# A change to a kernel

A Trainium2 kernel in raw Bass. Each change is traced through the code before it is run; then its result is given, and at the end why.

## The inputs

From the reference program:

~~~python
D_MODEL = 1024
BATCH = 1
SEQ = 1024
DEPTH = 1
DEC_BATCH = 8
DEC_SEQ = 8
PAST_LEN = 8192
PAGE_SIZE = 128
RW_HEAD = 64
RW_HEADS = D_MODEL // 128
RW_DIM = RW_HEADS * RW_HEAD
RW_DECAY_LORA = 64
RW_A_LORA = 64
RW_GATE_LORA = 128
RW_LN_EPS = 64e-5
RW_COLS = 3 * RW_DIM + RW_DECAY_LORA + RW_A_LORA + RW_GATE_LORA
SSM_DIM = D_MODEL
SSM_HEAD = 64
SSM_HEADS = SSM_DIM // SSM_HEAD
SSM_GROUPS = 2
SSM_STATE = 128
SSM_CONV = 4
SSM_CHUNK = 128
SSM_CONV_DIM = SSM_DIM + 2 * SSM_GROUPS * SSM_STATE
SSM_COLS = SSM_DIM + SSM_CONV_DIM + SSM_HEADS
GATE_COLS = 2 * D_MODEL
IN_COLS = RW_COLS + SSM_COLS + GATE_COLS
PEER_HEADS = 8
PEER_NKEYS = 128
PEER_EXPERTS = PEER_NKEYS * PEER_NKEYS
PEER_TOPK = 16
PEER_DKEY = 256
PEER_BLOCK = 128
NORM_EPS = 1e-6
kernel_name = 'rwkv7_mamba2_peer_hybrid_step'
~~~

The reference program's inputs, by name, type and shape:

~~~text
x_prompt: float32 [1, 1024, 1024]
x_sample: float32 [8, 8, 1024]
c_prompt: float32 [1, 1024]
c_sample: float32 [8, 1024]
state_shift: float32 [1, 8, 1024]
state_wkv: float32 [1, 8, 8, 64, 64]
state_conv: float32 [1, 8, 3, 1536]
state_ssm: float32 [1, 8, 16, 64, 128]
w_ada: float32 [1, 1024, 6144]
b_ada: float32 [1, 6144]
norm1_g: float32 [1, 1024]
w_in: float32 [1, 1024, 6416]
rw_mu: float32 [1, 1792]
rw_w0: float32 [1, 512]
rw_w2: float32 [1, 64, 512]
rw_a0: float32 [1, 512]
rw_a2: float32 [1, 64, 512]
rw_g2: float32 [1, 128, 512]
rw_k_k: float32 [1, 512]
rw_k_a: float32 [1, 512]
rw_r_k: float32 [1, 8, 64]
rw_ln_w: float32 [1, 512]
rw_ln_b: float32 [1, 512]
ssm_conv_w: float32 [1, 4, 1536]
ssm_conv_b: float32 [1, 1536]
ssm_dt_bias: float32 [1, 16]
ssm_A_log: float32 [1, 16]
ssm_D: float32 [1, 16]
ssm_norm_w: float32 [1, 1024]
w_pa: float32 [1, 512, 1024]
w_pb: float32 [1, 1024, 1024]
w_out: float32 [1, 1024, 1024]
norm2_g: float32 [1, 1024]
peer_wq: float32 [1, 1024, 2048]
peer_keys: float32 [1, 8, 2, 128, 128]
peer_u: float32 [1, 16384, 1024]
peer_v: float32 [1, 16384, 1024]
final_g: float32 [1024]
w_ada_f: float32 [1024, 2048]
b_ada_f: float32 [2048]
~~~

## The kernel

This version passes the check below. Parts that the changes do not touch are left out, as marked.

~~~python
from contextlib import ExitStack
import numpy as np
import concourse.bass as bass
from concourse import mybir
F32 = mybir.dt.float32
F32R = mybir.dt.float32r
I32 = mybir.dt.int32
U32 = mybir.dt.uint32
ALU = mybir.AluOpType
ACT = mybir.ActivationFunctionType
AX = mybir.AxisListType
P = 128
D = 1024
KC = D // P
# ... lines 15 to 36 left out
PH, NK, TOPK = 8, 128, 16
# ... lines 38 to 49 left out
ROW = 4 * P + D
ROW_V = 2 * P
ROW_RUNS = ((0, ROW_V + D), (P, ROW_V + D), (ROW_V, ROW_V + D + P), (ROW_V, ROW))
# ... lines 53 to 60 left out
class Progress:
    def __init__(self, sem, *steps, lead=1):
        self.sem, self.steps, self.n, self.lead = sem, list(steps), len(steps), lead
        assert len(set(steps)) == len(steps), steps
        self.next = 0
    def inc(self, step):
        assert self.steps[self.next % self.n] == step, (self.steps[self.next % self.n], step)
        self.next += 1
        return self.sem, 1
# ... lines 70 to 73 left out
    def now(self, step, r):
        return r * self.n + (self.n * self.lead + self.steps.index(step) + 1)
    def before(self, step, r):
# ... lines 77 to 81 left out
def col_tile(q, rows=COL_TILE):
# ... lines 83 to 91 left out
        self.nc, self.ctx, self.io, self.sems, self.old = nc, ctx, io, [], []
    def sem(self, name):
        self.sems.append(self.nc.alloc_semaphore(name=name))
        return self.sems[-1]
# ... lines 96 to 101 left out
    def twin(self, name, shape, at=None):
# ... lines 103 to 109 left out
def scale_gain(k, at, g, tiles=slice(0, 8)):
# ... lines 111 to 114 left out
def phase_start(k, pj, low_at):
    nc, io = k.nc, k.io
    NSMP = NSEQ * DSEQ
    xh, xl = pj.xh, pj.xl
    with ExitStack() as ctx:
        sb = lambda n, s, dt=F32: ctx.enter_context(nc.sbuf_tensor(n, s, dt))
# ... lines 121 to 165 left out
        with nc.Block() as block:
            @block.sync
            def _(sp):
                def weights(g):
# ... lines 170 to 263 left out
            def _(pe):
                def group(g):
                    pe.wait_ge(s_w[g % 2], 16 * (g // 2 + 1))
                    if g >= 2:
                        pe.wait_ge(s_row, g - 1)
                    for j in range(0, KC, COL_TILES):
                        for q in range(COL_TILES):
                            mm = nc.tensor.matmul(ps[g % 2][col_tile(q), :], k.cT[:, j + q, :], w[g % 2][:, j + q, :],
                                                  start=j == 0, stop=j == KC - COL_TILES)
                    mm.then_inc(s_mm, 1)
                def turn(g):
                    pe.wait_ge(s_row, g + 1)
                    if g >= 2:
                        pe.wait_ge(s_mod, g - 1)
                    for m in range(4):
                        mm = nc.tensor.matmul(pst[g % 2][:, m * NCOND:(m + 1) * NCOND], row[g % 2][:, m * P:(m + 1) * P],
                                              k.fold[:, 0:NCOND], start=True, stop=True)
                    mm.then_inc(s_turn, 1)
# ... lines 282 to 319 left out
            def _(dve):
# ... lines 321 to 350 left out
                def low(kc):
# ... lines 352 to 387 left out
def token_shift(dve, out, ext, mu, sub_done, wait_sub):
    for o, e in zip(out, ext):
        for ov, (prev, cur) in zip(token_views(o), predecessor_views(e)):
            last = dve.tensor_tensor(ov, prev, cur, ALU.subtract)
    last.then_inc(*sub_done)
    wait_sub()
    for o, e, m in zip(out, ext, mu):
        for ov, (_, cur) in zip(token_views(o), predecessor_views(e)):
            last = dve.scalar_tensor_tensor(out=ov, in0=ov, scalar=m, in1=cur, op0=ALU.mult, op1=ALU.add)
# ... lines 397 to 409 left out
        self.whole, self.size, self.at = whole, size, 0
# ... lines 411 to 419 left out
class Projection:
# ... lines 421 to 423 left out
        sb = lambda n, s, dt=F32: ctx.enter_context(nc.sbuf_tensor(n, s, dt))
        self.w = [sb(f"in_w{i}", [P, KC, P]) for i in range(2)]
        self.wh, self.wl = ([sb(f"in_w_{n}{i}", [P, KC, P], F32R) for i in range(2)] for n in ("high", "low"))
# ... lines 427 to 435 left out
        self.s_st = [k.sem(f"in_stored{i}") for i in range(2)]
# ... lines 437 to 439 left out
    def stored(self, eng, t):
# ... lines 441 to 450 left out
    def products(self, wh, wl, cols, parity, parts, blocks=range(KC), passes=(0, 1, 2), last=2):
# ... lines 452 to 482 left out
        io = self.k.io
# ... lines 484 to 508 left out
def phase_inputs(k, pj):
    nc, io = k.nc, k.io
    with ExitStack() as ctx:
# ... lines 512 to 524 left out
        rows = c_.take(SH, 3, T)
# ... lines 526 to 529 left out
        linv, lprev, cs, kk, rn, t1, kp, gate = (r_.take(P, T) for n in range(8))
# ... lines 531 to 552 left out
        s_st = k.sem("rwp_stored")
        s_rkeep = k.sem("rwp_keep_step")
        s_lora = k.sem("rwp_lora_step")
        PE = Progress(k.sem("rwp_pe"), "gate", "zw", "za", "norm", "bonus")
# ... lines 557 to 564 left out
        with nc.Block() as block:
# ... lines 566 to 642 left out
                            pe.wait_ge(AC.sem, AC.now("gate", r))
# ... lines 644 to 658 left out
            def _(act):
# ... lines 660 to 722 left out
                def turn(r, last):
# ... lines 724 to 730 left out
                    act.wait_ge(PE.sem, PE.now("gate", r))
# ... lines 732 to 751 left out
                    act.wait_ge(AC.sem, AC.now("gate", r))
# ... lines 753 to 873 left out
def make_masks(k, pool, s):
    g = k.nc.gpsimd
    n = [0]
    def stage(ops):
# ... lines 878 to 926 left out
        sb = lambda n, s: ctx.enter_context(k.nc.sbuf_tensor(f"{tag}_{n}{h}", s, F32))
# ... lines 928 to 935 left out
    nc, PE, AC, DV, h = k.nc, b.PE, b.AC, b.DV, ch.h
# ... lines 937 to 944 left out
    for p_, rows in heads:
# ... lines 946 to 952 left out
        for p_, rows in heads:
# ... lines 954 to 962 left out
        for p_, rows in heads:
# ... lines 964 to 968 left out
        for p_, rows in heads:
# ... lines 970 to 976 left out
    nc, PE, AC, h = k.nc, b.PE, b.AC, ch.h
# ... lines 978 to 987 left out
    v, PE, DV, h = k.nc.vector, b.PE, b.DV, ch.h
# ... lines 989 to 1026 left out
        sb = lambda n, s: ctx.enter_context(k.nc.sbuf_tensor(f"{tag}_{n}", s, F32))
# ... lines 1028 to 1033 left out
        self.PE = Progress(k.sem(f"{tag}_pe"), *in_turn_steps(chunks, ["mt", "tok"], [["mx"], ["xmx"]], levels), *each(after_pe))
# ... lines 1035 to 1039 left out
        after = lambda *steps: [f"{s}_0" for s in steps]
        self.PE = Progress(k.sem("rws_pe"), *in_turn_steps((0,), ["mt", "tok"], [["mx"], ["xmx"]], levels),
                           *after("rhs", "u", "y", "s"))
# ... lines 1043 to 1051 left out
        self.k, self.in5, self.S = k, right("in", [P, 5, NPAIR, CL]), right("state", [P, NSEQ, NPAIR, CL])
        self.s_in = k.sem("rws_loaded")
    def load(self, eng):
        io = self.k.io
# ... lines 1056 to 1062 left out
        self.rows = [right(f"rows{i}", [SH, 3, SL]) for i in range(2)]
# ... lines 1064 to 1071 left out
        rows = self.k.io["ssd_rows"]
# ... lines 1073 to 1078 left out
def phase_rw_prompt(k, rws, ssd):
    nc, io = k.nc, k.io
    BANK_Y, BANK_S, BANK_MOD = 0, 1, 2
    with ExitStack() as ctx:
        b = RwBuffers(k, ctx, "rwc", LEVELS, (0, 1), [], [], [], sets=2)
        PE, AC, DV = b.PE, b.AC, b.DV
# ... lines 1085 to 1088 left out
        sb = lambda n, s: ctx.enter_context(nc.sbuf_tensor(f"rwc_{n}", s, F32))
        in5 = [k.first_chunk] + [sb(f"in{i}", [P, 5, NPAIR, CL]) for i in range(1, 4)]
        S = sb("state", [P, NPAIR, CL])
# ... lines 1092 to 1108 left out
        R = NCH // 2
# ... lines 1110 to 1381 left out
                    def add(p_):
                        dve.wait_ge(s_pair, p_ + 1)
                        v.tensor_tensor(St[:, :, p_, :], b.ps[:, SBANK[p_], :].rearrange("p (s t) -> p s t", s=NSEQ),
                                        St[:, :, p_, :], ALU.add).then_inc(s_pair_add, 1)
# ... lines 1386 to 1420 left out
class HeadTiles:
    def __init__(self, k, center, ps):
        nc, at = k.nc, k.nc.sbuf_base
        over = lambda n, i: nc.alloc_sbuf_tensor_at(f"po_{n}", [P, T], dtype=F32, offset=at + 4 * T * i)
        self.k, self.at, self.center, self.ps = k, at, center, ps
        self.gate, self.bonus, self.square = over("gate0", 0), over("bonus0", 1), over("rw_square", 2)
# ... lines 1427 to 1430 left out
    def load_gates(self, eng, p_, gate, bonus):
        io = self.k.io
        eng.dma_start(gate[:, :], io["rw_gate"][p_]).then_inc(self.k.s_rw_in[p_ % 2], 16)
        eng.dma_start(bonus[:, :], io["rw_bonus"][p_]).then_inc(self.k.s_rw_in[p_ % 2], 16)
def phase_ssd_prompt(k, ssd, smp, oa, ob, d, z, S, ht):
    nc, io = k.nc, k.io
    with ExitStack() as ctx:
        sb = lambda n, s: ctx.enter_context(nc.sbuf_tensor(f"sp_{n}", s, F32))
        two = lambda n, s: [sb(f"{n}{i}", s) for i in range(2)]
        inx, rows, csb, s_x, s_in = ssd.inx, ssd.rows, ssd.csb, ssd.s_x, ssd.s_in
# ... lines 1441 to 1467 left out
        with nc.Block() as block:
# ... lines 1469 to 1596 left out
            def _(dve):
                v = nc.vector
                def front(c):
# ... lines 1600 to 1611 left out
                    for g in range(SG):
                        hh = slice(8 * g, 8 * g + 8)
                        last = v.tensor_tensor(ce[h][:, hh, :], ce[h][:, hh, :], bc(inx[c % 3][:, 10 + g:11 + g, :], [P, 8, SL]), ALU.mult)
                    last.then_inc(*DF.inc("ce"))
                    dve.wait_ge(AF.sem, AF.done("dec", c))
                    for g in range(SG):
                        hh = slice(8 * g, 8 * g + 8)
                        last = v.tensor_tensor(w[h][:, hh, :], w[h][:, hh, :], bc(cb[h][:, g:g + 1, :], [P, 8, SL]), ALU.mult)
                    last.then_inc(*DF.inc("w"))
                def back(c):
                    h = c % 2
                    dve.wait_ge(PB.sem, PB.done("y", c))
                    for i in range(KC):
                        last = v.scalar_tensor_tensor(out=ob[:, i, tok(c)], in0=inx[c % 3][:, i, :], scalar=d[:, i:i + 1], in1=yv[:, i, :],
# ... lines 1626 to 1629 left out
                    for g in range(SG):
                        sv = S[:, 8 * g:8 * g + 8, :]
                        last = v.tensor_tensor(sv, sv, ps[:, 3 + g, :].rearrange("p (h m) -> p h m", h=8), ALU.add)
# ... lines 1633 to 1642 left out
    (_, zp), (_, zs) = predecessor_views(k.io["proj"][Z0 + i])
# ... lines 1644 to 1654 left out
        self.inx, self.rows = k.lasting("ss_in", [P, NXBC, L]), k.lasting("ss_rows", [SH, 3, L])
# ... lines 1656 to 1659 left out
        io = self.k.io
# ... lines 1661 to 1693 left out
def phase_ssd_samples_and_post(k, smp, oa, ob, d, z, S_prompt, mw, ht, ms):
    nc, io = k.nc, k.io
    L = NSEQ * DSEQ
    GT = KC // SG
    GH = SH // SG
# ... lines 1699 to 1703 left out
    with ExitStack() as ctx:
        sb = lambda n, s: ctx.enter_context(nc.sbuf_tensor(f"ss_{n}", s, F32))
        inx, rows, csb = smp.inx, smp.rows, smp.csb
        ht.room(ctx)
        gate, bonus = ([first, sb(f"{n}1", [P, T])] for n, first in (("gate", ht.gate), ("bonus", ht.bonus)))
        assert NPAIR == 4
        S = sb("state", [P, NSEQ, SH, SD])
# ... lines 1711 to 1760 left out
        PE = Progress(k.sem("ss_pe"), "col", "bc", "x", "y", "sums")
# ... lines 1762 to 1769 left out
        with nc.Block() as block:
            @block.sync
            def _(sp):
                def load_gates(p_):
                    h = p_ % 2
                    if p_ >= 2:
                        sp.wait_ge(s_gate, p_ - 1)
                    ht.load_gates(sp, p_, gate[h], bonus[h])
# ... lines 1778 to 1811 left out
            def _(pe):
# ... lines 1813 to 1851 left out
                def heads_inside():
                    at(DV, "w")
                    for pair, out in enumerate(outs):
                        group = halves()[2 * pair // GH]
# ... lines 1856 to 2091 left out
def phase_merge(k, oa, ob, x1, rounded, rstd, mw, ms):
    nc, io = k.nc, k.io
    oa_r, ob_r, x1_r, xa_r = rounded
    as_f = lambda ap: ap.bitcast(F32)
    with ExitStack() as ctx:
        sb = lambda n, s, dt=F32: ctx.enter_context(nc.sbuf_tensor(f"mg_{n}", s, dt))
        def both(n, s):
            return sb(n, s), k.twin(f"mg_{n}_rounded", s)
# ... lines 2100 to 2140 left out
        PE = Progress(k.sem("mg_pe"), "a", "b")
# ... lines 2142 to 2149 left out
        with nc.Block() as block:
# ... lines 2151 to 2164 left out
                        sp.wait_ge(DV.sem, DV.done("sum", m - 2))
# ... lines 2166 to 2175 left out
                sp.wait_ge(DV.sem, DV.done("sum", KC - 1))
# ... lines 2177 to 2188 left out
            def _(pool):
                def low(out, raw, high, number):
# ... lines 2191 to 2200 left out
            def _(pe):
                def out_product(m):
                    out = pf[m % 2]
                    for kc in range(KC):
                        if m == 0:
                            pe.wait_ge(s_ml, kc + 1)
                        high, low = merged_high[kc], merged_r[:, kc, :]
# ... lines 2208 to 2266 left out
            def _(act):
                copy = lambda out, in_: nc.scalar.activation(out, in_, ACT.Copy)
# ... lines 2269 to 2277 left out
                def gates(m):
# ... lines 2279 to 2298 left out
                    act.wait_ge(DV.sem, DV.done("sum", kc))
# ... lines 2300 to 2338 left out
                    v.tensor_tensor(merged[:, m, :], ga[h][:, :], gb[h][:, :], ALU.add).then_inc(*DV.inc("sum"))
# ... lines 2340 to 2365 left out
    (xp, xs), (yp, ys), (_, ts) = token_views(x), token_views(y), token_views(tmp)
# ... lines 2367 to 2372 left out
GTILES = 4
TG = GTILES * P
TD = T - TG
# ... lines 2376 to 2378 left out
def phase_scores(k, early, x1, rstd, xg, xd, val, idx):
    nc, io = k.nc, k.io
    NQ = 2 * PH
    with ExitStack() as ctx:
        sb = lambda n, s: ctx.enter_context(nc.sbuf_tensor(f"sc_{n}", s, F32))
        w, wh, wl = early.u, early.uh, early.ul
# ... lines 2385 to 2409 left out
        with nc.Block() as block:
# ... lines 2411 to 2481 left out
                        pe.wait_ge(early.GE.sem, early.GE.now("all", g - 2))
                    early.group(pe, g, g)
            @block.scalar
            def _(act):
# ... lines 2486 to 2498 left out
                def high(kc):
# ... lines 2500 to 2541 left out
            def _(dve):
# ... lines 2543 to 2554 left out
                def low(kc):
                    b = k.mod[:, SH2 + kc, 0:1]
                    for name, x, to, of in parts:
                        dve.wait_ge(NH.sem, NH.done(name, kc))
                        high = x[0][:, kc, to].bitcast(F32)
# ... lines 2560 to 2603 left out
NPAIRS = NK // 2
TB = 64
NTB = TD // TB
BATCH = 4
WEIGHT_PIECES = 4
SPREAD_GROUPS = 6
# ... lines 2610 to 2619 left out
class EarlyGroups:
# ... lines 2621 to 2624 left out
        self.k, self.count = k, count
        self.s_u = [k.sem(f"eg_u{i}_loaded") for i in range(2)]
        self.s_st = [k.sem(f"eg_act{i}_stored") for i in range(2)]
# ... lines 2628 to 2630 left out
        self.UL = Progress(k.sem("eg_u_low"), "all")
    def shared_buffers(self, ctx):
        sb = lambda n, dt=F32: ctx.enter_context(self.k.nc.sbuf_tensor(f"eg_{n}", [P, KC, P], dt))
# ... lines 2634 to 2640 left out
        sb = lambda n, s, dt=F32: ctx.enter_context(self.k.nc.sbuf_tensor(f"eg_{n}", s, dt))
# ... lines 2642 to 2650 left out
    def banks(self, ctx, tag, count=RING):
# ... lines 2652 to 2662 left out
            sp.wait_ge(self.UL.sem, self.UL.now("all", g))
            self.load(sp, g + 2, par)
    def store(self, sp, g, par):
        sp.wait_ge(self.GE.sem, self.GE.now("all", g))
# ... lines 2667 to 2669 left out
    def all_stored(self, sp):
        for i in range(2):
            sp.wait_ge(self.s_st[i], 32 * (self.count // 2) + 32)
# ... lines 2673 to 2682 left out
    def pair(self, par, number):
        return self.RING // 2 * number + par // 2
    def high(self, act, g, par, number):
# ... lines 2686 to 2688 left out
    def low(self, pool, g, par):
        if self.exists(g):
            pool.wait_ge(self.UH.sem, self.UH.now("all", g))
# ... lines 2692 to 2695 left out
        pe.wait_ge(self.UL.sem, self.UL.now("all", g))
        pe.wait_ge(self.GE.sem, self.GE.earlier("all", self.depth, g))
        at = self.part(g, par)
# ... lines 2699 to 2702 left out
    def group(self, pe, g, par):
        for _ in self.products(pe, g, par):
            pass
    def gelu(self, act, g, par, number):
        act.wait_ge(self.PU.sem, self.PU.now("all", g))
        act.wait_ge(self.s_st[par % 2], 32 * self.pair(par, number) + 32)
        self.k.nc.scalar.activation(self.out[par % 2][:, :], self.ps[par][:, :], ACT.Gelu).then_inc(*self.GE.inc("all"))
# ... lines 2710 to 2712 left out
def phase_topk(k, early, val, idx, selT, where, gates):
# ... lines 2714 to 2716 left out
    with ExitStack() as ctx:
        sb = lambda n, s, dt=F32: ctx.enter_context(nc.sbuf_tensor(f"tk_{n}", s, dt))
# ... lines 2719 to 2736 left out
        PE = Progress(k.sem("tk_pe"), "turned")
# ... lines 2738 to 2742 left out
        def select(v, j, jj, slot, n, DV, done, done_before):
# ... lines 2744 to 2784 left out
            for side in range(2):
# ... lines 2786 to 2788 left out
                for h in range(PH):
                    e_ = eq[r, TOPK * h:TOPK * h + TOPK, :]
                    last = v.tensor_tensor(e_, e_, bc(idh[:, h, side, :].unsqueeze(1), [n, TOPK, TOPK]), ALU.mult)
# ... lines 2792 to 2803 left out
            v.tensor_reduce(ssum[r, :], prob[r, :, :], AX.X, ALU.add).then_inc(*DV.inc("sum"))
# ... lines 2805 to 2807 left out
            gate = out[r, 2, :] if dense else gates[:, bass.ds(jj, 1), :].rearrange("p a k -> p (a k)")
# ... lines 2809 to 2874 left out
                        pe.wait_ge(DV.sem, DV.now("gate", jj))
# ... lines 2876 to 2899 left out
def phase_spread(k, early, selT):
    nc, io = k.nc, k.io
# ... lines 2902 to 2905 left out
    SG_ = SPREAD_GROUPS
    FILL = SG_ * 3 * KC // NB
    NHOT = NTB * NB
    PIECES = WEIGHT_PIECES
    HALF = BATCH // 2
    LOW, HIGH = 2, 3
    with ExitStack() as ctx:
        sb = lambda n, s, dt=F32: ctx.enter_context(nc.sbuf_tensor(f"wt_{n}", s, dt))
# ... lines 2914 to 2917 left out
        stages = sb("stage", [P, 2, NK, TB])
        stage = [stages[:, 1], stages[:, 0]]
        iota = ctx.enter_context(nc.psum_tensor("wt_iota_ps", [P, NK], F32))
        ps = ctx.enter_context(nc.psum_tensor("wt_ps", [P, BANKS, BATCH, 2, NK], F32))
        early.banks(ctx, "wte", 2)
        EACH, ERING = 2 * SG_, early.RING
        assert EACH % ERING == 0
        s_io = k.sem("wt_iota_step")
# ... lines 2926 to 2931 stand in the diff
        OH = Progress(k.sem("wt_onehots"), *[s for pair in zip(hots, batches) for s in pair])
        GA = Progress(k.sem("wt_gated"), *batches)
        PE = Progress(k.sem("wt_matmul"), *batches)
        EV = Progress(k.sem("wt_evac"), *batches)
        def blocks(eng, body):
            with eng.Fori(0, NTB // 2) as r:
# ... lines 2938 to 2940 left out
        def in_line(body):
            for b in range(NTB):
                body(b, b % 2, b // 2)
        def group(r, h, i):
            g = TOPK_EARLY + SG_ * h + i
            return EACH * r + g, g % ERING, EACH // ERING * r + g // ERING
        late = TOPK_EARLY - 1 + early.RING
# ... lines 2948 to 2953 stand in the diff
                nc.gpsimd.iota(iota_i, [[1, NK]], base=0, channel_multiplier=0).then_inc(s_io, 1)
                pool.wait_ge(s_io, 1)
                nc.gpsimd.tensor_copy(iota_sb[:, :], iota_i).then_inc(s_io, 1)
                early.low(pool, *late_group[:2])
                def body(b, slot, r):
                    for i in range(SG_):
                        g, par, _ = group(r, slot, i)
                        early.low(pool, g + ERING, par)
# ... lines 2962 to 2972 stand in the diff
                        g, par, _ = group(r, h, i)
# ... lines 2974 to 2993 stand in the diff
                OH.credit(dve)
                def split(n, lo, hi):
                    dve.wait_ge(s_high, n)
# ... lines 2997 to 3005 left out
                def add_low(m):
                    b, n = divmod(m, NB)
                    dve.wait_ge(CP.sem, CP.now(batches[n], b))
# ... lines 3009 to 3055 left out
            def _(act):
# ... lines 3057 to 3064 left out
                def gate(m):
# ... lines 3066 to 3092 left out
SLOTS = 2
NSLOT = SLOTS * GTILES
def phase_experts_and_final(k, first, x, where, gates, acc, acc_tok):
    nc, io = k.nc, k.io
    with ExitStack() as ctx:
# ... lines 3098 to 3119 stand in the diff
        s_row = [k.sem(f"ex_rows{i}_loaded") for i in range(NSLOT)]
        s_zero = k.sem("ex_acc_zeroed")
        jobs = [f"u{s}{c}" for s in range(2) for c in range(2)]
        outs = [f"d{n}" for n in range(KC)]
        PU = Progress(k.sem("ex_u_products"), *jobs)
        PV = Progress(k.sem("ex_v_products"), *outs)
        GE = Progress(k.sem("ex_gelu"), *jobs)
        UH = Progress(k.sem("ex_u_high"), "u0", "u1")
        VH = Progress(k.sem("ex_v_high"), "v0", "v1")
        WH = Progress(k.sem("ex_w_high"), "w0", "w1")
        UL = Progress(k.sem("ex_u_low"), "u0", "u1")
# ... lines 3131 to 3134 left out
        GS = Progress(k.sem("ex_slot_gates"), "all")
        WS = Progress(k.sem("ex_slot_weights"), *[f"x{i}" for i in range(NSLOT)])
        SX = Progress(k.sem("ex_slot_added"), *[f"x{i}" for i in range(NSLOT)], lead=2)
# ... lines 3138 to 3150 left out
        s_xg = [k.sem(f"fin_x1_gathered{i}_loaded") for i in range(KC // 2)]
        s_xd = [k.sem(f"fin_x1_dense{i}_loaded") for i in range(KC // 2)]
        each_m = lambda name: [f"{name}{m}" for m in range(KC)]
        FP = Progress(k.sem("fin_pe"), *each_m("turn"), "sum_g", "spread_g", "sum_d", "spread_d")
# ... lines 3155 to 3158 left out
        at_of = lambda eng: (lambda S_, step: eng.wait_ge(S_.sem, S_.done(step)))
        s_st = k.sem("fin_stored")
        R = NPAIRS // 2 - 1
# ... lines 3162 to 3179 stand in the diff
                def load_u(r):
                    for s in range(2):
                        sp.wait_ge(UL.sem, UL.now(f"u{s}", r - 1))
                        sp.dma_start(u[s][:, :, :], io["u"][2 * r + s]).then_inc(s_u[s], 16)
                def load_v(r):
                    for s in range(2):
                        sp.wait_ge(VL.sem, VL.now(f"v{s}", r - 1))
                        sp.dma_start(vt[s][:, :], io["v"][2 * r + s]).then_inc(s_v[s], 16)
                def load_gates(r, first=False):
                    for s in range(2):
                        if not first:
                            sp.wait_ge(MU.sem, MU.now(f"w{s}", r - 1))
                        grp = 2 * r + s
                        sl = slice(grp, grp + 1) if isinstance(grp, int) else bass.ds(grp, 1)
# ... lines 3194 to 3205 stand in the diff
                sp.wait_ge(SX.sem, SLOTS_DONE)
                for s_part, part in ((s_xg, slice(0, TG)), (s_xd, slice(TG, T))):
                    for i in range(KC // 2):
                        sp.dma_start(xf[:, 2 * i:2 * i + 2, part], io["x1"][:, 2 * i:2 * i + 2, part]).then_inc(s_part[i], 16)
                for i in range(KC // 2):
                    sp.wait_ge(FA.sem, FA.done(f"y_g{2 * i + 1}"))
                    sp.dma_start(io["y_out"][:, 2 * i:2 * i + 2, 0:TG], xf[:, 2 * i:2 * i + 2, 0:TG]).then_inc(s_st, 16)
                sp.wait_ge(FD.sem, FD.done("y_s"))
                sp.dma_start(io["y_out"][:, :, SEQ:T], xf[:, :, SEQ:T]).then_inc(s_st, 16)
                for m in range(KC):
                    S_ = FD if m % 2 else FA
                    sp.wait_ge(S_.sem, S_.done(f"y_d{m}"))
                    sp.dma_start(io["y_out"][:, m, TG:SEQ], xf[:, m, TG:SEQ]).then_inc(s_st, 16)
                sp.wait_ge(s_st, 16 * (KC // 2 + 1 + KC))
            @block.gpsimd
            def _(pool):
                table = io["expert_rows"].rearrange("a b d -> (a b) d")
# ... lines 3223 to 3230 stand in the diff
                    nc.gpsimd.tensor_copy(here[par][:, :, :], where[:, :, bass.ds(SLOTS * r, SLOTS)]).then_inc(s_here, 1)
                    pool.wait_ge(s_here, r + 1)
# ... lines 3233 to 3243 stand in the diff
            def _(pe):
                def u_job(ug, j):
                    r, _, _ = ug
                    s, c = divmod(j, 2)
                    if c == 0:
                        pe.wait_ge(UL.sem, UL.now(f"u{s}", r))
                    pe.wait_ge(GE.sem, GE.back(j, 2, r))
                    for mm in group_products(nc, psa[c], uh[s], ul[s], x, *DENSE_CHUNKS[c]):
                        last = mm
                    last.then_inc(*PU.inc(jobs[j]))
                def v_job(vg, n):
                    r, par, _ = vg
                    if n == 0:
                        pe.wait_ge(VL.sem, VL.now("v1", r))
                        pe.wait_ge(WL.sem, WL.now("w1", r))
                    free = AD.now(outs[n - 3], r) if n >= 3 else AD.before(outs[LAST_IN_BANK[n]], r)
                    pe.wait_ge(AD.sem, free)
                    ch = slice(n * P, (n + 1) * P)
                    passes = [(a_[s][par], b_[s][par]) for s in range(2) for a_, b_ in ((vh, wh), (vh, wl), (vl, wh))]
                    for i, (a_, b_) in enumerate(passes):
                        for c, (lo, hi) in enumerate(DENSE_CHUNKS):
                            mm = nc.tensor.matmul(pso[n % 3][:, c, 0:hi - lo], a_[:, ch], b_[:, lo:hi],
                                                  start=i == 0, stop=i == len(passes) - 1)
                    mm.then_inc(*PV.inc(outs[n]))
                def both(ug, vg):
# ... lines 3269 to 3274 stand in the diff
                    if m == 0:
                        pe.wait_ge(SX.sem, SLOTS_DONE)
                        pe.wait_ge(GE.sem, GE.now("u11", LAST_R))
                    elif m >= 2:
                        at(FD, f"res_g{m - 2}")
                    for t in range(GTILES):
                        mm = nc.tensor.transpose(psa[m % 2][:, t * P:(t + 1) * P], acc_tok[:, t, m * P:(m + 1) * P], k.ident[:, :])
                    mm.then_inc(*FP.inc(f"turn{m}"))
# ... lines 3283 to 3308 left out
                def closing(vg):
# ... lines 3310 to 3315 left out
                    v_job(vg, 5)
                    v_job(vg, 6)
                    spread(0, "g")
                    v_job(vg, 7)
                    dense_sums()
# ... lines 3321 to 3327 stand in the diff
                def u_high(r, s):
                    act.wait_ge(s_u[s], 16 * r + 16)
                    copy(uh[s][:, :, :], u[s][:, :, :]).then_inc(*UH.inc(f"u{s}"))
                def v_high(r, par, s):
                    act.wait_ge(s_v[s], 16 * r + 16)
                    copy(vh[s][par][:, :], vt[s][:, :]).then_inc(*VH.inc(f"v{s}"))
                def gelu(r, s, c):
                    a, b = DENSE_CHUNKS[c]
                    act.wait_ge(PU.sem, PU.now(f"u{s}{c}", r))
                    if c == 0:
                        act.wait_ge(WL.sem, WL.before(f"w{s}", r))
                    nc.scalar.activation(w[s][:, a:b], psa[c][:, 0:b - a], ACT.Gelu).then_inc(*GE.inc(f"u{s}{c}"))
                def w_high(r, par, s):
                    act.wait_ge(MU.sem, MU.now(f"w{s}", r))
                    copy(wh[s][par][:, :], w[s][:, :]).then_inc(*WH.inc(f"w{s}"))
                def group(ug, more=True):
                    r, par, _ = ug
                    copy(gate[par][:, :, :], gates[:, :, bass.ds(SLOTS * r, SLOTS)]).then_inc(*GS.inc("all"))
                    for s in range(2):
                        gelu(r, s, 0)
                        v_high(r, par, s)
                        gelu(r, s, 1)
                        if more:
                            u_high(r + 1, s)
                        w_high(r, par, s)
                def first_group(ug):
# ... lines 3354 to 3367 stand in the diff
                    nc.scalar.activation(part, sums, ACT.Ln, scale=1.0 / D, bias=k.const[:, 0:1]).then_inc(*FA.inc(f"ln_{g}"))
                def rstd(part, g):
                    at(FA, f"ln_{g}")
# ... lines 3371 to 3375 left out
                def closing(vg):
                    act.wait_ge(SX.sem, SLOTS_DONE)
                    copy(pick[:, :, :], bc(k.ident[:, 0:P:COL_TILE].unsqueeze(2), [P, COL_TILES, P])).then_inc(*FA.inc("pick"))
# ... lines 3379 to 3387 left out
                    nc.scalar.activation(sq[:, :, dense:TD], xf[:, :, SEQ:T], ACT.Square).then_inc(*FA.inc("square_s"))
                    ln(rs[:, 1, :], sums_ps["d"], "d")
                    rstd(rs[:, 1, :], "d")
                    for m in range(KC):
                        shifted(m, slice(0, TG), "g")
                    for m in range(0, KC, 2):
                        shifted(m, slice(TG, SEQ), "d")
                for S_ in (GE, UH, VH, WH, GS):
# ... lines 3396 to 3403 stand in the diff
                subtract = lambda out, in0, in1: v.tensor_tensor(out, in0, in1, ALU.subtract)
                def u_low(r, s):
                    dve.wait_ge(UH.sem, UH.now(f"u{s}", r))
                    subtract(ul[s][:, :, :], u[s][:, :, :], as_f32(uh[s][:, :, :])).then_inc(*UL.inc(f"u{s}"))
                def v_low(r, par, s):
                    dve.wait_ge(VH.sem, VH.now(f"v{s}", r))
                    subtract(vl[s][par][:, :], vt[s][:, :], as_f32(vh[s][par][:, :])).then_inc(*VL.inc(f"v{s}"))
                def weigh(r, s):
                    dve.wait_ge(s_g[s], 16 * r + 16)
                    dve.wait_ge(GE.sem, GE.now(f"u{s}1", r))
                    v.tensor_tensor(w[s][:, :], w[s][:, :], flat(g[s][:, :, :]), ALU.mult).then_inc(*MU.inc(f"w{s}"))
                def w_low(r, par, s):
                    dve.wait_ge(WH.sem, WH.now(f"w{s}", r))
                    subtract(wl[s][par][:, :], w[s][:, :], as_f32(wh[s][par][:, :])).then_inc(*WL.inc(f"w{s}"))
                def add(vg, n):
                    if vg is None:
                        return
                    r, _, _ = vg
                    dve.wait_ge(PV.sem, PV.now(outs[n], r))
                    dve.wait_ge(AD.sem, AD.before(outs[n], r))
                    a_ = acc[:, n, :].rearrange("p (c t) -> p c t", c=2)
                    v.tensor_tensor(a_, pso[n % 3][:, :, 0:DHALF], a_, ALU.add).then_inc(*AD.inc(outs[n]))
                def slot_weight(r, par, i):
                    j, t = divmod(i, GTILES)
                    at = ROW_ACT[t] - ROW_RUNS[t][0]
                    dve.wait_ge(s_row[i], 16 * r + 16)
                    if i == 0:
                        dve.wait_ge(GS.sem, GS.now("all", r))
                    v.tensor_tensor_reduce(out=rows[i][:, at:at + P], in0=rows[i][:, at:at + P], in1=k.ident[:, :],
                                           scale=gate[par][:, t, j:j + 1], scalar=0.0, op0=ALU.mult, op1=ALU.add,
                                           accum_out=wsp[:, i:i + 1]).then_inc(*WS.inc(f"x{i}"))
                def slot(r, par, i):
                    t = i % GTILES
# ... lines 3437 to 3442 stand in the diff
                    r, par, number = ug
                    slots = iter(range(NSLOT))
                    def two_slots():
                        pair = [next(slots), next(slots)]
                        for i in pair:
                            slot_weight(r, par, i)
                        for i in pair:
                            slot(r, par, i)
                    two_slots()
                    add(vg, 0)
                    two_slots()
                    v_low(r, par, 0)
                    add(vg, 1)
                    weigh(r, 0)
                    two_slots()
                    w_low(r, par, 0)
                    if more:
                        u_low(r + 1, 0)
                    add(vg, 2)
                    v_low(r, par, 1)
                    weigh(r, 1)
                    add(vg, 3)
                    w_low(r, par, 1)
                    add(vg, 4)
                    two_slots()
                    for n in range(5, KC):
# ... lines 3469 to 3488 stand in the diff
                x_smp, acc_smp = xf[:, :, SEQ:T], acc[:, :, dense:TD]
                def gathered_residual(m):
                    if m % 2 == 0:
                        dve.wait_ge(s_xg[m // 2], 16)
                    at(FP, f"turn{m}")
# ... lines 3494 to 3514 left out
                def closing(vg):
# ... lines 3516 to 3536 left out
                                        ALU.add).then_inc(*FD.inc(f"y_d{m + 1}"))
                for S_ in (UL, VL, MU, WL, AD, WS, SX):
                    S_.credit(dve)
# ... lines 3540 to 3549 stand in the diff
        for name, shape in (("proj", (PROJ_TILES + 1, P, TX)), ("rwc", (NCH + 1, P, 5, NPAIR, CL)),
                            ("rw_gate", (NPAIR, P, T)), ("rw_bonus", (NPAIR, P, T)), ("rw_y", (NCH + 1, P, NPAIR, CL)),
                            ("xbc", (NXBC, P, T)), ("ssd_rows", (SH, 3, T)), ("x1", (P, KC, T)),
                            ("weights", (NTB, NK, NK, TB)), ("expert_rows", (NK, NK, ROW))):
# ... lines 3554 to 3563 left out
        with ExitStack() as until_merge:
# ... lines 3565 to 3612 left out
            k.s_wq = [k.sem(f"sc_w{i}_loaded") for i in range(2)]
# ... lines 3614 to 3618 left out
        with ExitStack() as mixer:
            sb = lambda n, shape, dt=F32: mixer.enter_context(nc.sbuf_tensor(n, shape, dt))
            xd = [sb(f"x_dense_{n}", [P, KC, TD], F32R) for n in ("high", "low")]
            where = sb("where", [P, GTILES, PH * TOPK], U32)
            gates = sb("gates", [P, GTILES, PH * TOPK])
            early = EarlyGroups(k, NK)
# ... lines 3625 to 3631 stand in the diff
                    nc.sbuf_tensor("x_gathered_low", [P, KC, TG], F32R) as xgl:
                xg = [xgh, xgl]
                with nc.sbuf_tensor("selT", [P, 4, TD], F32) as selT:
# ... lines 3635 to 3644 left out
            acc_tok = sb("acc_tok", [P, GTILES, D])
# ... lines 3646 to 3724 left out
~~~

## The check

Each version is built for the chip and then run in the instruction-level simulator with its race detector on. The run must end, and the outputs must be finite and agree with the reference within bounds. A version can fail by a data race, a semaphore race, a deadlock, NaN or inf, wrong values, a read of memory that it has not written, or a refusal by the build. The simulator fills memory that was never written with NaN and refuses most reads of bytes that still belong to an earlier tile.

## Change 1, to the kernel above

~~~diff
--- before.py
+++ after.py
@@ -2926,6 +2926,7 @@
         s_high = k.sem("wt_gates_rounded")
         s_low = k.sem("wt_gates_split")
         s_st = k.s_weights_stored = [k.sem(f"wt_stored{i}") for i in range(2)]
+        k.s_u_next = [k.sem(f"ex_u{s}_loaded") for s in range(2)]
         batches = [f"batch{n}" for n in range(NB)]
         hots = [f"hot{n}" for n in range(NB)]
         CP = Progress(k.sem("wt_high_copied"), *batches)
@@ -2948,6 +2949,15 @@
         late_group = (late, late % ERING, late // ERING)
         def ring(m):
             return m * BATCH % RING
+        def store_piece(sp, b, slot, i):
+            f = slice(NK // PIECES * i, NK // PIECES * (i + 1))
+            sp.dma_start(io["weights"][b][:, f, :].rearrange("e f t -> e (f t)"),
+                         stage[slot][:, f, :].rearrange("p f t -> p (f t)")).then_inc(s_st[slot], 16)
+        def store_last_block(sp):
+            sp.wait_ge(EV.sem, EV.now(batches[-1], NTB - 1))
+            for i in range(PIECES):
+                store_piece(sp, NTB - 1, 0, i)
+        k.store_last_gates = store_last_block
         with nc.Block() as block:
             @block.gpsimd
             def _(pool):
@@ -2962,11 +2972,14 @@
                 blocks(pool, body)
             @block.sync
             def _(sp):
-                def store_piece(b, slot, i):
-                    f = slice(NK // PIECES * i, NK // PIECES * (i + 1))
-                    sp.dma_start(io["weights"][b][:, f, :].rearrange("e f t -> e (f t)"),
-                                 stage[slot][:, f, :].rearrange("p f t -> p (f t)")).then_inc(s_st[slot], 16)
-                def groups_beside_store(r, h, stored):
+                def loads_of_loop():
+                    sp.wait_ge(s_st[1], 16 * (PIECES * (NTB // 2) + 1))
+                    for s in range(2):
+                        sp.dma_start(k.v_first[s][:, :], io["v"][s]).then_inc(k.s_v_first[s], 16)
+                    for s in range(2):
+                        sp.wait_ge(early.UL.sem, early.UL.now("all", early.count + s))
+                        sp.dma_start(early.u[s][:, :, :], io["u"][2 + s]).then_inc(k.s_u_next[s], 16)
+                def groups_beside_store(r, h, stored, last=False):
                     if stored is not None:
                         sp.wait_ge(EV.sem, EV.now(batches[-1], stored))
                     for i in range(SG_):
@@ -2974,20 +2987,16 @@
                         early.load_next(sp, g + 2, par)
                         early.store(sp, g, par)
                         if stored is not None and i < PIECES:
-                            store_piece(stored, (h - 1) % 2, i)
-                def pair(r):
+                            store_piece(sp, stored, (h - 1) % 2, i)
+                        if last and i == SG_ - 2:
+                            loads_of_loop()
+                def pair(r, last=False):
                     for h in (1, 2):
-                        groups_beside_store(r, h, 2 * r + (h - 1))
+                        groups_beside_store(r, h, 2 * r + (h - 1), last and h == 2)
                 groups_beside_store(0, 0, None)
                 with sp.Fori(0, NTB // 2 - 1) as r:
                     pair(r)
-                pair(NTB // 2 - 1)
-                sp.wait_ge(s_st[1], 16 * (PIECES * (NTB // 2) + 1))
-                for s in range(2):
-                    sp.dma_start(k.v_first[s][:, :], io["v"][s]).then_inc(k.s_v_first[s], 16)
-                sp.wait_ge(EV.sem, EV.now(batches[-1], NTB - 1))
-                for i in range(PIECES):
-                    store_piece(NTB - 1, 0, i)
+                pair(NTB // 2 - 1, True)
             @block.vector
             def _(dve):
                 v = nc.vector
@@ -3098,22 +3107,25 @@
         sb = lambda n, s, dt=F32: ctx.enter_context(nc.sbuf_tensor(f"ex_{n}", s, dt))
         u, uh, ul = first.u, first.uh, first.ul
         vt = k.v_first
-        vh, vl = ([[sb(f"v_{n}{s}{i}", [P, D], F32R) for i in range(2)] for s in range(2)] for n in ("high", "low"))
-        g = [sb(f"g{s}", [P, NTB, TB]) for s in range(2)]
-        assert nc.sbuf_base == k.v_first_at, (nc.sbuf_base, k.v_first_at)
-        sb("v_room", [P, 2 * D])
-        w = [sb(f"w{s}", [P, TD]) for s in range(2)]
-        wh, wl = ([[sb(f"w_{n}{s}{i}", [P, TD], F32R) for i in range(2)] for s in range(2)] for n in ("high", "low"))
         length = [b - a for a, b in ROW_RUNS]
         rows_at = nc.sbuf_base
         rows = [sb(f"rows{i}", [P, length[i % GTILES]]) for i in range(NSLOT)]
         rows_end = nc.sbuf_base
+        assert nc.sbuf_base == k.v_first_at, (nc.sbuf_base, k.v_first_at)
+        sb("v_room", [P, 2 * D])
+        v_parts = lambda i: [[sb(f"v_{n}{s}{i}", [P, D], F32R) for s in range(2)] for n in ("high", "low")]
+        even = v_parts(0)
+        g = [sb(f"g{s}", [P, NTB, TB]) for s in range(2)]
+        odd = v_parts(1)
+        vh, vl = ([[even[n][s], odd[n][s]] for s in range(2)] for n in range(2))
+        wh, wl = ([[sb(f"w_{n}{s}{i}", [P, TD], F32R) for i in range(2)] for s in range(2)] for n in ("high", "low"))
+        w = [sb(f"w{s}", [P, TD]) for s in range(2)]
         here = [sb(f"here{i}", [P, GTILES, SLOTS], U32) for i in range(2)]
         gate = [sb(f"gate{i}", [P, GTILES, SLOTS]) for i in range(2)]
         wsp = sb("wsp", [P, NSLOT])
         psa = [ctx.enter_context(nc.psum_tensor(f"ex_psa{i}", [P, 512], F32)) for i in range(2)]
         pso = [ctx.enter_context(nc.psum_tensor(f"ex_pso{i}", [P, 2, 512], F32)) for i in range(3)]
-        s_u = [k.sem(f"ex_u{s}_loaded") for s in range(2)]
+        s_u = k.s_u_next
         s_v = k.s_v_first
         s_g = [k.sem(f"ex_g{s}_loaded") for s in range(2)]
         s_here = k.sem("ex_here_staged")
@@ -3162,18 +3174,20 @@
         LAST_R = NPAIRS - 1
         SLOTS_DONE = SX.now(f"x{NSLOT - 1}", LAST_R)
         LAST_IN_BANK = [max(n for n in range(KC) if n % 3 == i) for i in range(3)]
-        def schedule(eng, first, both, last):
+        def schedule(eng, first, second, both, last):
             first((0, 0, 0))
-            with eng.Fori(0, R) as r:
-                both((2 * r + 1, 1, r), (2 * r, 0, r))
+            second((1, 1, 0), (0, 0, 0))
+            with eng.Fori(0, R - 1) as r:
                 both((2 * r + 2, 0, r + 1), (2 * r + 1, 1, r))
+                both((2 * r + 3, 1, r + 1), (2 * r + 2, 0, r + 1))
+            both((NPAIRS - 2, 0, R), (NPAIRS - 3, 1, R - 1))
             both((NPAIRS - 1, 1, R), (NPAIRS - 2, 0, R))
             last((NPAIRS - 1, 1, R))
         as_f32 = lambda ap: ap.bitcast(F32)
-        def gates_and_rows_stored(eng):
+        in_last_turn = lambda ug: isinstance(ug[0], int) and ug[0] == NPAIRS - 1
+        def gates_stored(eng):
             eng.wait_ge(k.s_weights_stored[0], 16 * (WEIGHT_PIECES * (NTB // 2 + 1) + 1))
             eng.wait_ge(k.s_weights_stored[1], 16 * (WEIGHT_PIECES * (NTB // 2) + 1))
-            first.all_stored(eng)
         with nc.Block() as block:
             @block.sync
             def _(sp):
@@ -3194,12 +3208,15 @@
                         sp.dma_start(g[s][:, :, :], io["weights"][:, :, sl, :].rearrange("b p e t -> p b (e t)")).then_inc(s_g[s], 16)
                 for s in range(2):
                     sp.sem_inc(s_u[s], 16)
-                load_u(1)
-                gates_and_rows_stored(sp)
+                k.store_last_gates(sp)
+                gates_stored(sp)
                 load_gates(0, True)
                 load_v(1)
+                load_u(2)
                 load_gates(1)
-                with sp.Fori(1, NPAIRS - 1) as r:
+                load_v(2)
+                load_gates(2)
+                with sp.Fori(2, NPAIRS - 1) as r:
                     load_u(r + 1)
                     load_v(r + 1)
                     load_gates(r + 1)
@@ -3223,8 +3240,8 @@
                 index = lambda ap: bass.IndirectOffsetOnAxis(ap=ap, axis=0)
                 one = pool.alloc_register("ex_one")
                 pool.reg_mov(one, 1)
-                gates_and_rows_stored(pool)
-                def turn(r, par):
+                first.all_stored(pool)
+                def turn(r, par, pause=None):
                     pool.wait_ge(s_zero, one)
                     pool.reg_alu(one, one, 1, ALU.max)
                     pool.wait_ge(SX.sem, SX.earlier(f"x{NSLOT - 1}", 2, r))
@@ -3233,11 +3250,15 @@
                     pool.reg_alu(one, one, 1, ALU.max)
                     for i in range(NSLOT):
                         j, t = divmod(i, GTILES)
+                        if i == pause:
+                            gates_stored(pool)
                         pool.wait_ge(SX.sem, SX.before(f"x{i}", r))
                         pool.reg_alu(one, one, 1, ALU.max)
                         pool.indirect_dma_start(rows[i][:, :], None, table, index(here[par][:, t, j:j + 1]),
                                                 element_offset=ROW_RUNS[t][0]).then_inc(s_row[i], 16)
-                with pool.Fori(0, NPAIRS // 2) as r:
+                turn(0, 0, NSLOT // 2)
+                turn(1, 1)
+                with pool.Fori(1, NPAIRS // 2) as r:
                     for par in range(2):
                         turn(2 * r + par, par)
             @block.tensor
@@ -3269,6 +3290,16 @@
                     for n in range(KC):
                         if n < len(jobs):
                             u_job(ug, n)
+                        v_job(vg, n)
+                def second(ug, vg):
+                    u_job(ug, 0)
+                    u_job(ug, 1)
+                    v_job(vg, 0)
+                    v_job(vg, 1)
+                    u_job(ug, 2)
+                    v_job(vg, 2)
+                    u_job(ug, 3)
+                    for n in range(3, KC):
                         v_job(vg, n)
                 at = at_of(pe)
                 def turn(m):
@@ -3321,7 +3352,7 @@
                     spread(1, "d")
                 PU.credit(pe)
                 PV.credit(pe)
-                schedule(pe, lambda ug: [u_job(ug, j) for j in range(len(jobs))], both, closing)
+                schedule(pe, lambda ug: [u_job(ug, j) for j in range(len(jobs))], second, both, closing)
             @block.scalar
             def _(act):
                 copy = lambda out, in_: nc.scalar.activation(out, in_, ACT.Copy)
@@ -3354,14 +3385,26 @@
                     r, par, _ = ug
                     copy(gate[par][:, :, :], gates[:, :, bass.ds(SLOTS * r, SLOTS)]).then_inc(*GS.inc("all"))
                     for s in range(2):
-                        gelu(r, 0, s)
+                        v_high(r, par, s)
+                    for s in range(2):
+                        gelu(r, s, 0)
+                        gelu(r, s, 1)
+                        u_high(r + 1, s)
+                    for s in range(2):
+                        w_high(r, par, s)
+                def second_group(ug, vg):
+                    r, par, _ = ug
+                    copy(gate[par][:, :, :], gates[:, :, bass.ds(SLOTS * r, SLOTS)]).then_inc(*GS.inc("all"))
+                    gelu(r, 0, 0)
+                    gelu(r, 0, 1)
+                    for s in range(2):
                         v_high(r, par, s)
                     gelu(r, 1, 0)
-                    u_high(r + 1, 0)
+                    w_high(r, par, 0)
                     gelu(r, 1, 1)
-                    w_high(r, par, 0)
                     w_high(r, par, 1)
-                    u_high(r + 1, 1)
+                    for s in range(2):
+                        u_high(r + 1, s)
                 at = at_of(act)
                 def ln(part, sums, g):
                     at(FP, f"sum_{g}")
@@ -3396,8 +3439,8 @@
                     S_.credit(act)
                 for s in range(2):
                     act.sem_inc(*UH.inc(f"u{s}"))
-                with_last = lambda ug, vg: group(ug, more=not isinstance(ug[0], int))
-                schedule(act, first_group, with_last, closing)
+                with_last = lambda ug, vg: group(ug, more=not in_last_turn(ug))
+                schedule(act, first_group, second_group, with_last, closing)
             @block.vector
             def _(dve):
                 v = nc.vector
@@ -3437,6 +3480,9 @@
                     at = ROW_V - ROW_RUNS[t][0]
                     dve.wait_ge(WS.sem, WS.now(f"x{i}", r))
                     dve.wait_ge(SX.sem, SX.back(i, GTILES, r))
+                    if isinstance(r, int) and r == 0 and i < GTILES:
+                        v.tensor_scalar(acc_tok[:, t, :], rows[i][:, at:at + D], wsp[:, i:i + 1], None, ALU.mult).then_inc(*SX.inc(f"x{i}"))
+                        return
                     v.scalar_tensor_tensor(out=acc_tok[:, t, :], in0=rows[i][:, at:at + D], scalar=wsp[:, i:i + 1],
                                            in1=acc_tok[:, t, :], op0=ALU.mult, op1=ALU.add).then_inc(*SX.inc(f"x{i}"))
                 def group(ug, vg, more=True):
@@ -3469,20 +3515,46 @@
                         add(vg, n)
                     if more:
                         u_low(r + 1, 1)
+                def two_slots(r, par, i):
+                    for j in (i, i + 1):
+                        slot_weight(r, par, j)
+                    for j in (i, i + 1):
+                        slot(r, par, j)
                 def first_group(ug):
                     r, par, number = ug
-                    v_low(r, par, 0)
-                    v_low(r, par, 1)
-                    u_low(r + 1, 0)
+                    for s in range(2):
+                        v_low(r, par, s)
+                    for s in range(2):
+                        two_slots(r, par, 2 * s)
+                        u_low(r + 1, s)
                     for s in range(2):
                         weigh(r, s)
                         w_low(r, par, s)
+                def second_group(ug, vg):
+                    r, par, number = ug
+                    before, its = vg[0:2]
+                    two_slots(before, its, 4)
+                    add(vg, 0)
+                    add(vg, 1)
+                    two_slots(before, its, 6)
+                    add(vg, 2)
+                    weigh(r, 0)
+                    v_low(r, par, 0)
+                    w_low(r, par, 0)
+                    add(vg, 3)
+                    v_low(r, par, 1)
+                    two_slots(r, par, 0)
+                    add(vg, 4)
+                    weigh(r, 1)
+                    add(vg, 5)
+                    w_low(r, par, 1)
+                    u_low(r + 1, 0)
+                    add(vg, 6)
+                    two_slots(r, par, 2)
+                    add(vg, 7)
                     u_low(r + 1, 1)
-                    for i in range(0, NSLOT, 2):
-                        for j in (i, i + 1):
-                            slot_weight(r, par, j)
-                        for j in (i, i + 1):
-                            slot(r, par, j)
+                    two_slots(r, par, 4)
+                    two_slots(r, par, 6)
                 at = at_of(dve)
                 smp = lambda ap: ap.rearrange("p m (s t) -> p m s t", s=NSEQ)
                 cond = lambda first: bc(k.mod[:, first:first + KC, 1:NCOND].unsqueeze(3), [P, KC, NSEQ, DSEQ])
@@ -3540,10 +3612,8 @@
                 for s in range(2):
                     dve.sem_inc(*UL.inc(f"u{s}"))
                 v.memset(acc[:, :, :], 0.0).then_inc(s_zero, 1)
-                v.memset(acc_tok[:, :, :], 0.0).then_inc(s_zero, 1)
-                first.all_stored(dve)
-                dve.wait_ge(s_zero, 2)
-                schedule(dve, first_group, lambda ug, vg: group(ug, vg, more=not isinstance(ug[0], int)), closing)
+                dve.wait_ge(s_zero, 1)
+                schedule(dve, first_group, second_group, lambda ug, vg: group(ug, vg, more=not in_last_turn(ug)), closing)
 def program(nc, io):
     with ExitStack() as ctx:
         k = Core(nc, ctx, io)
@@ -3625,7 +3695,7 @@
             k.squares_at = nc.sbuf_base
             assert k.squares_at == k.w_q_at
             early.shared_buffers(mixer)
-            k.v_first_at = nc.sbuf_base + 4 * (KC * TD + GTILES * D + 8 * D + 2 * NTB * TB)
+            k.v_first_at = nc.sbuf_base + 4 * (KC * TD + GTILES * D + SLOTS * sum(b - a for a, b in ROW_RUNS))
             k.v_first = [nc.alloc_sbuf_tensor_at(f"ex_v{s}", [P, D], dtype=F32, offset=k.v_first_at + 4 * D * s) for s in range(2)]
             k.s_v_first = [k.sem(f"ex_v{s}_loaded") for s in range(2)]
             with nc.sbuf_tensor("x_gathered_high", [P, KC, TG], F32R) as xgh, \
~~~

### Trace

1. The hunks in order.
- Spread semaphores: `k.s_u_next` is created in the spread phase.
- Spread helpers: `store_piece` takes `sp`; the last gate block's stores move into `k.store_last_gates`.
- Spread sync: `loads_of_loop` loads `v_first` and `early.u` for r=1 inside the last pair.
- Expert buffers: new order rows, `v_room`, even v parts, g, odd v parts, wh/wl, w.
- Schedule: a `second` turn is peeled off.
- Sync: the last gate stores are issued here, then gates, v and u up to r=2.
- Pool: waits `first.all_stored` only; `gates_stored` comes before slot 4 of turn 0.
- PE, ACT, DVE: `second` and `second_group`, a reordered `first_group`, and r=0 slots 0..3 writing `acc_tok` with no memset.
- `k.v_first_at` gets a new formula.

2. Semaphore value of the stage wait. NTB = TD//TB. With T = 1024+64 = 1088 and TG = 512, TD = 576 and NTB = 9. Slot 1 holds blocks 1, 3, 5, 7: 4 x 4 pieces plus the one extra credit gives 16*(4*4+1) = 272, the constant in `loads_of_loop`. Block 7's pieces are issued in the h=1 part of the last pair, before h=2. The value can be met.

3. `s_u`. The spread phase adds 16 by DMA and the expert phase adds 16 with `sp.sem_inc(s_u[s], 16)`. `u_high(1, s)` waits 16*1+16 = 32, so both are required, whichever comes first. `load_u(2)` waits for UL of r=1 before its own DMA, so only one DMA per slot is in flight. The wait for r=2 is 48. Closed.

4. Progress order. ACT `first_group` gives GE u00, u01, u10, u11 and UH u0, u1. DVE gives slots x0..x3 in the first turn, x4..x7 of r=0 in the second, then x0..x7 of r=1. WS, SX, AD, MU, WL and UL all keep their step order, so the asserts in `inc` hold.

5. Does the second turn deadlock? PE: u0, u1, v0, v1, u2, v2, u3, then v3 on. `u_job(ug, 2)` waits for GE u00 of r=1, and ACT issues that gelu once WL w0 of r=0 is done, which is in DVE's `first_group`. ACT's `w_high(1, par, 0)` waits for DVE `weigh(1, 0)`, which follows `add(vg, 2)`; PE issues v2 before u3, so that add needs no later ACT step. `v_high(1)` needs `load_v(1)`, which needs VL of r=0. `load_u(2)` needs UL of r=1, given in `first_group`. The first weigh needs `load_gates(0)`, after `store_last_gates` and `gates_stored`, both of which depend only on spread work. Pool's turn 0 waits for `s_zero` at 1, which the one memset gives. No cycle appears in the printed lines.

6. `acc_tok` without a memset. For r=0, i<4, `tensor_scalar` writes `acc_tok[:, t, :]` whole for t = 0..3. For i=4..7, r is still the Python integer 0 but i is not below GTILES, so it accumulates, after `SX.back(i, GTILES, r)`. Written before read.

7. Offsets of the new layout, in bytes from the `sbuf_base` used for `v_first_at`. Row lengths are 1280, 1152, 1152, 1280 = 4864 floats, twice that is 9728.
- acc and acc_tok: 4*(4608+4096) = 34816, so 0..34816.
- rows 0..3: 34816..54272. rows 4..7: 54272..73728.
- v_room: 73728..81920, which matches the new formula and the assert.
- even v high and low: 4 x 4096, 81920..98304.
- g: 2 x 2304, 98304..102912.
- odd v parts: 102912..119296.
- wh/wl: 4 x 2304, 119296..128512.
- w: 128512..133120.
The total equals the old total, so space is not the issue.

8. Which bytes are still live when the expert block begins? `store_piece(sp, NTB - 1, 0, i)` reads `stage[0]`, which is `stages[:, 1]`, NK*TB*4 = 32768 bytes. Its DMAs are issued by sync inside the expert block, while the other engines already work. So every early writer must miss a 32768-byte window, or wait for the stores.

9. Who waits? Waiters on `gates_stored` are sync (before `load_gates(0, True)`, so g, and through s_v also the odd v parts) and pool before slot 4. wh/wl follow `weigh`, which waits `s_g`. Those writers are ordered after the stores.
Not ordered: the DVE memset of acc; rows 0..3, behind `first.all_stored` only; v_first, behind `s_st[1]` only; `v_high(0, 0, s)` with `act.wait_ge(s_v[s], 16 * r + 16)`, satisfied by the spread phase's load, and then `v_low`; and `gelu(0, s, c)` into w, which waits PU and `WL.before`, a credited value. PE's first u jobs need only UL, preset by `dve.sem_inc`. None of these chains passes through the last block's stores from `stage[0]`.

10. Is there a window for `stage[0]`? The spans written only after the stores are 54272..73728 (19456 bytes) and 98304..128512 (4608+16384+9216 = 30208 bytes). Both are shorter than 32768. So wherever the window lies below 133120, it meets an unordered early writer.

11. Can `stage[0]` lie wholly above 133120? The spread allocations before `stages` are partly left out, so its exact start is not printed. A bound helps. Below the base lie at least `xd` (2 x 8 x 576 x 4 = 36864), `where` and `gates` (2048 each), and the shared u, uh, ul pairs (6 x 4096 = 24576), 65536 bytes in all. A window starting at 133120 ends at 65536+133120+32768 = 231424, above 229376 (224 KiB); the Trainium skill's SBUF page gives 224 KiB active and about 208 KiB usable. The spread phase would not fit. The window is therefore below.

12. Where does it most likely meet? `x_gathered` (32768) and `selT` (9216) lie below the spread buffers, so `stage[0]` starts at 74752 or higher and ends at 107520 or higher. If it starts below 98304 it covers even v parts, written by `v_high(0)` or `v_low(0)`. If it starts at 98304 or above it ends at 131072 or above, covering w0 (128512..130816), written by `gelu(0, 0, c)`. Old order check: early old writers were vh/vl up to 67584 and w at 80384..84992, while the rows at 94208..133120 waited for the gates; that left a 48128-byte room above 84992. The new order has no such room.

13. Could the ACT write be ordered by time? The DMA page of the Trainium skill says that only the completion semaphore tells when a DMA has finished; issue order does not. ACT waits on no `s_weights_stored` in its printed first turn. Nothing orders the DMA read of `stage[0]` against the ACT write.

14. Weighing. The counts, step orders and first writes close. The moved store of the last gate block leaves its source live under buffers that ACT writes at once, and the arithmetic gives an overlap on every placement that fits. The detector should report an unordered DMA read against an engine write; corrupted gates would be the later effect. The remaining doubt is the left-out placement of the spread buffers.

Verdict before the run: it fails with a data race (chance of passing: 17 in 100).

### Result

The version passed the check. It also gave the right result on a Trainium2 chip.

## Why change 1 passed

A near version failed with a data race:

~~~text
RaceCondition: Single-core race (core 0)
WRITE(eg_u_high0) without proper synchronization with prior op READ(eg_u_high0) which is PE instruction #14212, but this WRITE is only synchronized with PE instructions through #14210.
Prior Instruction I-24654 :  PE Matmult out=[dt.float32@ex_psa1_set:[[512, 128], [1, 288]]] in=[dt.float32r@x_dense_low_set+288:[[4608, 128], [1, 288]], dt.float32r@eg_u_high0_set:[[1024, 128], [1, 128]]] start_tensor_calc=False stop_tensor_calc=False tile_size=(128, 128) tile_position=(0, 0) 
[cut]
~~~

From that version to this one:

~~~diff
--- before.py
+++ after.py
@@ -3387,9 +3387,8 @@
                     for s in range(2):
                         v_high(r, par, s)
-                    for c in range(2):
-                        gelu(r, 0, c)
-                        u_high(r + 1, c)
-                    for c in range(2):
-                        gelu(r, 1, c)
+                    for s in range(2):
+                        gelu(r, s, 0)
+                        gelu(r, s, 1)
+                        u_high(r + 1, s)
                     for s in range(2):
                         w_high(r, par, s)
@@ -3527,7 +3526,6 @@
                         v_low(r, par, s)
                     for s in range(2):
+                        two_slots(r, par, 2 * s)
                         u_low(r + 1, s)
-                    two_slots(r, par, 0)
-                    two_slots(r, par, 2)
                     for s in range(2):
                         weigh(r, s)
~~~

The narrowest place is ACT's first turn, where `u_high(r + 1, s)` overwrites `uh[s]`, the stationary operand of both chunk jobs of group s. `copy(uh[s]...)` itself waits only on `s_u[s]`. The protection is the order `gelu(r, s, 0)`, `gelu(r, s, 1)`, `u_high(r + 1, s)`: the second gelu waits `PU.now(f"u{s}{c}", r)` for chunk 1, so PE has finished the last read of `uh[s]`.

The near version ran `gelu(r, 0, c)` then `u_high(r + 1, c)`. For c=0 only `u00` had been waited for. The message names exactly that pair: the write of `eg_u_high0` against a Matmult into `ex_psa1` reading `x_dense_low` at +288, the second dense chunk, so job `u01`. The rule comes from the message and the code: the overwriting engine needs a wait that covers the buffer's last reader.

The moved stores are the other risk. Between buffers written early, the new layout leaves a span written only after them: g, odd v parts and all wh/wl, bytes 98304 to 137728 from the base, 39424 bytes, enough for the 32768 of `stage[0]`. Its exact start is not printed; the clean run fits this placement.

The trace in hindsight. The forecast was wrong. Step 7 miscounted `wh, wl = ([[sb(f"w_{n}{s}{i}", ...) for i in range(2)] for s in range(2)] for n in ("high", "low"))` as four tiles. It makes eight, so 18432 bytes: wh/wl end at 137728 and w at 142336.

Step 10 then called the later span 30208 bytes; it is 39424, so `stage[0]` can fit. Step 12's second branch fails with it: a window from 98304 ends at 131072, short of w at 137728. Its old-order figures are wrong too: rows began at 103424 and the room above 84992 was 57344 bytes. Step 11's bound still holds, and more strongly. Step 13 is right that ACT waits for no such store, but an overlap was never shown.

Step 2 puts block 7's pieces in the wrong half. `pair(r, last)` stores block `2 * r + (h - 1)`, so in the last pair (r = 3) the h=1 part stores block 6 and the h=2 part stores block 7. Its value of 272 can still be met, because pieces 0 to 3 are issued before `loads_of_loop()` runs at `i == SG_ - 2`.

Step 5 traced the new turns for deadlock only. No step asked which wait lets `u_high(r + 1, s)` overwrite `uh[s]`, though `u_job` shows two jobs reading it.

To carry over. When buffers are reordered so a late DMA's source can stay live, count every loop of a nested tile comprehension before calling the room too small. When a copy-in is moved between consumer steps, check that the waits before it cover every job that reads the old contents.
